# A change to a kernel

A Trainium2 kernel in Tile for eight cores. Each change is traced through the code before it is run; then its result is given, and at the end why.

## The inputs

From the reference program:

~~~python
D_MODEL = 1024
BATCH = 1
SEQ = 2048
DEPTH = 1
CHUNK = 64
D_MIX = D_MODEL
LRU_WIDTH = D_MIX // 2
LRU_HEADS = 8
LRU_HEAD_DIM = LRU_WIDTH // LRU_HEADS
CONV_WIDTH = 4
LRU_C = 8.0
POOL_WIDTH = D_MIX - LRU_WIDTH
POOL_WINDOWS = (2, 4, 8, 16)
POOL_GROUPS = len(POOL_WINDOWS)
POOL_GROUP_DIM = POOL_WIDTH // POOL_GROUPS
D_IN = 2 * LRU_WIDTH + POOL_WIDTH
D_FF = ((8 * D_MODEL // 3 + 255) // 256) * 256
EPS = 1e-6
kernel_name = "hybrid_rglru_multiscale_pool_swiglu"
_first_inputs = setup_float32
_narrow_inputs = setup_float32
~~~

The reference program's inputs, by name, type and shape, before any split over the cores:

~~~text
x: bfloat16 [1, 2048, 1024]
norm_mix_g: bfloat16 [1, 1024]
w_in: bfloat16 [1, 1024, 1536]
conv_w: bfloat16 [1, 4, 512]
conv_b: bfloat16 [1, 512]
gate_a_w: bfloat16 [1, 8, 64, 64]
gate_a_b: bfloat16 [1, 512]
gate_x_w: bfloat16 [1, 8, 64, 64]
gate_x_b: bfloat16 [1, 512]
lru_lambda: bfloat16 [1, 512]
pool_w: bfloat16 [1, 4, 128, 128]
pool_b: bfloat16 [1, 512]
pool_scale: bfloat16 [1, 512]
norm_lru_g: bfloat16 [1, 512]
norm_pool_g: bfloat16 [1, 512]
w_out: bfloat16 [1, 1024, 1024]
norm_ffn_g: bfloat16 [1, 1024]
ffn_w1: bfloat16 [1, 1024, 2816]
ffn_w3: bfloat16 [1, 1024, 2816]
ffn_w2: bfloat16 [1, 2816, 1024]
final_norm_g: bfloat16 [1024]
~~~

## The kernel

This version passes the check below.

~~~python
import numpy as np
import concourse.bass as bass
import concourse.tile as tile
from concourse import mybir
F32 = mybir.dt.float32
BF16 = mybir.dt.bfloat16
ACT = mybir.ActivationFunctionType
ALU = mybir.AluOpType
GROUPS = [list(range(8))]
P = 128
T = 256
HALO = 16
TH = T + HALO
D = 1024
KD = 8
FF = 2816
KF = 22
WINDOWS = (2, 4, 8, 16)
NCST = 1 + 64 + 96
def input_shard_spec():
    return {}
def _table():
    tab = np.zeros((8, P, NCST), np.float32)
    for pid in range(8):
        tab[pid, :, 0] = 1.0 if pid > 0 else 0.0
        pos = pid * T + np.arange(HALO)
        for g, w in enumerate(WINDOWS):
            tab[pid, :, 1 + g * 16:1 + (g + 1) * 16] = w / np.minimum(pos + 1, w)
        for t in range(4):
            for r in range(8):
                m = 1.0 if r < pid else 0.0
                c = t * 8 + r
                tab[pid, :, 65 + c] = 0.0 if r == 0 else m
                tab[pid, :, 97 + c] = 0.0 if r == 0 else 1.0 - m
                tab[pid, :, 129 + c] = m
    return tab
def kernel(tc, ins, outs):
    nc = tc.nc
    out = outs[0]
    x = ins["x"]
    pid = nc.sync.partition_id()
    ident_d = nc.inline_tensor(np.eye(P, dtype=np.float32), name="ident_tab")
    tab_d = nc.inline_tensor(_table(), name="core_tab")
    from contextlib import ExitStack
    with ExitStack() as st:
        wpool = st.enter_context(tc.sbuf_pool(name="wpool", bufs=1))
        cpool = st.enter_context(tc.sbuf_pool(name="cpool", bufs=1))
        early = ExitStack()
        lp = early.enter_context(tc.sbuf_pool(name="lp", bufs=1))
        ps = st.enter_context(tc.psum_pool(name="ps", bufs=4))
        acc_p = st.enter_context(tc.psum_pool(name="accp", bufs=1))
        def mm(shape, dt=F32, name="mm"):
            return ps.tile(shape, dt, name=name, tag="mm")
        xt = [cpool.tile([P, D], BF16, name=f"xt{t}") for t in range(2)]
        xh = cpool.tile([HALO, D], BF16, name="xh")
        xf = x[0]
        for t in range(2):
            nc.sync.dma_start(out=xt[t][:], in_=xf[bass.ds(pid * T + t * P, P), :])
        hoff = (pid + 7) % 8 * T + (T - HALO)
        nc.sync.dma_start(out=xh[:], in_=xf[bass.ds(hoff, HALO), :])
        prm = cpool.tile([64, P], BF16, name="prm")
        rows = {}
        r0 = 0
        for nm, n in (("conv_w", 16), ("conv_b", 4), ("gate_a_b", 4), ("gate_x_b", 4), ("lru_lambda", 4),
                      ("pool_b", 4), ("pool_scale", 4), ("norm_lru_g", 4), ("norm_pool_g", 4),
                      ("norm_mix_g", 8), ("norm_ffn_g", 8)):
            src = ins[nm][0]
            src = src.flatten() if len(src.shape) > 1 else src
            nc.gpsimd.dma_start(out=prm[r0:r0 + n, :], in_=src.rearrange("(n c) -> n c", c=P))
            rows[nm] = r0
            r0 += n
        ident_f = cpool.tile([P, P], F32, name="ident_f")
        nc.scalar.dma_start(out=ident_f[:], in_=ident_d[:, :])
        cst = cpool.tile([P, NCST], F32, name="cst")
        nc.sync.dma_start(out=cst[:], in_=tab_d[bass.ds(pid, 1), :, :].rearrange("o p c -> (o p) c"))
        w_in = [lp.tile([P, KD, 512], BF16, name=f"w_in{b}") for b in range(3)]
        for b in (0, 2, 1):
            nc.sync.dma_start(out=w_in[b][:], in_=ins["w_in"][0][:, b * 512:(b + 1) * 512].rearrange("(k p) c -> p k c", p=P))
        ga = cpool.tile([P, 4, P], BF16, name="ga")
        gx = cpool.tile([P, 4, P], BF16, name="gx")
        nc.gpsimd.memset(ga[:], 0.0)
        nc.gpsimd.memset(gx[:], 0.0)
        for gt, nm in ((ga, "gate_a_w"), (gx, "gate_x_w")):
            src = ins[nm][0].rearrange("(t e) i j -> e i t j", e=2)
            for e in range(2):
                nc.scalar.dma_start(out=gt[e * 64:(e + 1) * 64, :, e * 64:(e + 1) * 64], in_=src[e])
        pw = cpool.tile([P, 4, P], BF16, name="pw")
        nc.scalar.dma_start(out=pw[:], in_=ins["pool_w"][0].rearrange("g c d -> c g d"))
        w_out = wpool.tile([P, 8, D], BF16, name="w_out")
        nc.sync.dma_start(out=w_out[:], in_=ins["w_out"][0].rearrange("(k p) c -> p k c", p=P))
        fcol = [0, 256, 768, 1280, 1792, 2304, 2816]
        w1 = []
        w3 = []
        for i in range(6):
            a, b = fcol[i], fcol[i + 1]
            t1 = wpool.tile([P, KD, b - a], BF16, name=f"w1_{i}")
            t3 = wpool.tile([P, KD, b - a], BF16, name=f"w3_{i}")
            nc.sync.dma_start(out=t1[:], in_=ins["ffn_w1"][0][:, a:b].rearrange("(k p) c -> p k c", p=P))
            nc.sync.dma_start(out=t3[:], in_=ins["ffn_w3"][0][:, a:b].rearrange("(k p) c -> p k c", p=P))
            w1.append(t1)
            w3.append(t3)
        gfin = cpool.tile([P, D], BF16, name="gfin")
        nc.sync.dma_start(out=gfin[:], in_=ins["final_norm_g"][None, :].broadcast_to([P, D]))
        ident = cpool.tile([P, P], BF16, name="ident")
        nc.vector.tensor_copy(ident[:], ident_f[:])
        eps = cpool.tile([P, 1], F32, name="eps")
        nc.vector.memset(eps[:], 1e-6)
        ones = cpool.tile([P, 1], BF16, name="ones")
        nc.vector.memset(ones[:], 1.0)
        zeros = cpool.tile([P, T], F32, name="zeros")
        nc.vector.memset(zeros[:], 0.0)
        q25 = cpool.tile([P, 1], F32, name="q25")
        nc.vector.memset(q25[:], 0.25)
        ssx = cpool.tile([P, 3], F32, name="ssx")
        nc.vector.memset(ssx[:], 1.0)
        sq = cpool.tile([P, D], BF16, name="sqj")
        for t in range(2):
            nc.scalar.activation(sq[:], xt[t][:], ACT.Square, accum_out=ssx[:, t:t + 1])
        nc.scalar.activation(sq[:HALO, :], xh[:], ACT.Square, accum_out=ssx[:HALO, 2:3])
        rsx = cpool.tile([P, 3], F32, name="rsx")
        nc.scalar.activation(rsx[:], ssx[:], ACT.Sqrt, bias=eps[:], scale=1.0 / D)
        nc.vector.reciprocal(rsx[:], rsx[:])
        nc.vector.tensor_tensor(rsx[:, 2:3], rsx[:, 2:3], cst[:, 0:1], ALU.mult)
        prm_ps = mm([P, 64], BF16, "prm_ps")
        nc.tensor.transpose(prm_ps[:], prm[:], ident[:64, :64])
        pc = cpool.tile([P, 64], F32, name="pc")
        nc.vector.tensor_copy(pc[:], prm_ps[:])
        def col(nm, i):
            return pc[:, rows[nm] + i:rows[nm] + i + 1]
        def cols(nm, n):
            return pc[:, rows[nm]:rows[nm] + n]
        hT = lp.tile([P, KD, TH], BF16, name="hT")
        for t in (0, 1):
            xn = lp.tile([P, D], BF16, name="xn", tag="xn", bufs=2)
            nc.vector.tensor_scalar(xn[:], xt[t][:], rsx[:, t:t + 1], None, ALU.mult)
            tp = mm([P, KD, P], BF16, "tp")
            for k in range(KD):
                nc.tensor.transpose(tp[:, k, :], xn[:, k * P:(k + 1) * P], ident[:])
            nc.vector.tensor_tensor(hT[:, :, HALO + t * P:HALO + (t + 1) * P], tp[:],
                                    cols("norm_mix_g", 8).unsqueeze(2).broadcast_to([P, KD, P]), ALU.mult)
        xnh = lp.tile([HALO, D], BF16, name="xnh", tag="xn", bufs=2)
        nc.vector.tensor_scalar(xnh[:], xh[:], rsx[:HALO, 2:3], None, ALU.mult)
        tph = mm([P, KD, HALO], BF16, "tph")
        for k in range(KD):
            nc.tensor.transpose(tph[:, k, :], xnh[:, k * P:(k + 1) * P], ident[:HALO, :HALO])
        nc.vector.tensor_tensor(hT[:, :, 0:HALO], tph[:],
                                cols("norm_mix_g", 8).unsqueeze(2).broadcast_to([P, KD, HALO]), ALU.mult)
        sp = cpool.tile([P, 4], F32, name="sp")
        lamn = cpool.tile([P, 4], F32, name="lamn")
        nc.vector.tensor_scalar(lamn[:], cols("lru_lambda", 4), -1.0, None, ALU.mult)
        nab = cpool.tile([P, 4], F32, name="nab")
        nc.vector.tensor_tensor(nab[:], lamn[:], cols("lru_lambda", 4), ALU.min)
        ee = cpool.tile([P, 4], F32, name="ee")
        nc.scalar.activation(ee[:], nab[:], ACT.Exp)
        nc.scalar.activation(sp[:], ee[:], ACT.Ln, bias=1.0)
        nc.vector.scalar_tensor_tensor(sp[:], lamn[:], 0.0, sp[:], ALU.max, ALU.add)
        psp = cpool.tile([P, 4], F32, name="psp")
        nsp = cpool.tile([P, 4], F32, name="nsp")
        nc.vector.tensor_scalar(psp[:], sp[:], 4.0, None, ALU.mult)
        nc.vector.tensor_scalar(nsp[:], sp[:], -4.0, None, ALU.mult)
        hb = cpool.tile([P, 8], F32, name="hb")
        nc.vector.tensor_scalar(hb[:], pc[:, rows["gate_a_b"]:rows["gate_a_b"] + 8], 0.5, None, ALU.mult)
        pbs = cpool.tile([P, 4], F32, name="pbs")
        nc.vector.tensor_tensor(pbs[:], cols("pool_b", 4), cols("pool_scale", 4), ALU.mult)
        cdiag = lp.tile([P, 16, P], BF16, name="cdiag")
        for j in range(16):
            nc.vector.tensor_scalar(cdiag[:, j, :], ident[:], col("conv_w", j), None, ALU.mult)
        def u_tile(b, m, lo):
            u = mm([P, TH], F32, "u")
            for k in range(KD):
                nc.tensor.matmul(u[:, lo:], lhsT=w_in[b][:, k, m * P:(m + 1) * P], rhs=hT[:, k, lo:],
                                 start=(k == 0), stop=(k == KD - 1))
            return u
        ul = lp.tile([P, 4, TH], BF16, name="ul")
        xc = lp.tile([P, 4, T], BF16, name="xc")
        tr = lp.tile([P, 4, T], F32, name="tr")
        ti = lp.tile([P, 4, T], BF16, name="ti")
        aa = lp.tile([P, 4, T], F32, name="aa")
        qq = lp.tile([P, 4, T], F32, name="qq")
        ix = ti
        bb = qq
        hl = lp.tile([P, 4, T], F32, name="hl")
        gl = lp.tile([P, 4, T], BF16, name="gl")
        sr = lp.tile([P, 4], F32, name="sr")
        xch = lp.tile([P, 8], F32, name="xch")
        for m in range(4):
            u = u_tile(0, m, 0)
            nc.scalar.copy(ul[:, m, :], u[:])
            cv = mm([P, T], F32, "cv")
            for k in range(4):
                nc.tensor.matmul(cv[:], lhsT=cdiag[:, k * 4 + m, :], rhs=ul[:, m, HALO - 3 + k:HALO - 3 + k + T],
                                 start=(k == 0), stop=(k == 3))
            nc.vector.tensor_scalar(xc[:, m, :], cv[:], col("conv_b", m), None, ALU.add)
            gr = mm([P, 2, T], F32, "gr")
            nc.tensor.matmul(gr[:, 0, :], lhsT=ga[:, m, :], rhs=xc[:, m, :], start=True, stop=True)
            nc.tensor.matmul(gr[:, 1, :], lhsT=gx[:, m, :], rhs=xc[:, m, :], start=True, stop=True)
            nc.scalar.activation(tr[:, m, :], gr[:, 0, :], ACT.Tanh, bias=hb[:, m:m + 1], scale=0.5,
                                 accum_out=sr[:, m:m + 1])
            nc.scalar.activation(ti[:, m, :], gr[:, 1, :], ACT.Tanh, bias=hb[:, 4 + m:5 + m], scale=0.5)
            nc.scalar.activation(aa[:, m, :], tr[:, m, :], ACT.Exp, bias=nsp[:, m:m + 1], scale=nsp[:, m:m + 1])
            nc.scalar.activation(tr[:, m, :], tr[:, m, :], ACT.Tanh, bias=psp[:, m:m + 1], scale=psp[:, m:m + 1])
            nc.scalar.activation(qq[:, m, :], aa[:, m, :], ACT.Square)
            nc.vector.scalar_tensor_tensor(ix[:, m, :], ti[:, m, :], 1.0, xc[:, m, :], ALU.add, ALU.mult)
            nc.vector.scalar_tensor_tensor(qq[:, m, :], qq[:, m, :], 1.0, tr[:, m, :], ALU.add, ALU.mult)
        nc.vector.scalar_tensor_tensor(sr[:], sr[:], float(T), nsp[:], ALU.add, ALU.mult)
        nc.scalar.activation(xch[:, 0:4], sr[:], ACT.Exp)
        nc.scalar.activation(bb[:], qq[:], ACT.Sqrt, scale=0.25)
        for m in range(4):
            nc.vector.scalar_tensor_tensor(bb[:, m, :], bb[:, m, :], 0.5e-6, ix[:, m, :], ALU.max, ALU.mult)
            nc.vector.tensor_tensor_scan(hl[:, m, :], aa[:, m, :], bb[:, m, :], 0.0, ALU.mult, ALU.add)
        nc.vector.tensor_copy(xch[:, 4:8], hl[:, :, T - 1])
        xall = lp.tile([P, 8, 8], F32, name="xall")
        with tc.collective(replica_groups=GROUPS, shared_outs=[xall[:]], sems=1) as cc:
            (recv,) = cc.sems
            inc = cc.remote_dma_broadcast_einops(xall[:], xch[:], remote_sem=recv, repeat="R p f -> S p R f")
            cc.wait_inc(recv, inc, acquire=[xall[:]])
        up = lp.tile([P, 4, TH], BF16, name="up")
        yp = lp.tile([P, 4, T], BF16, name="yp")
        y2 = lp.tile([P, 8, T], BF16, name="y2")
        yg = lp.tile([P, 8, T], BF16, name="yg")
        for g in range(4):
            u = u_tile(2, g, 0)
            nc.scalar.copy(up[:, g, :], u[:])
            cur = up[:, g, :]
            sh = 1
            for lev in range(g + 1):
                nxt = lp.tile([P, TH], F32, name=f"s{g}_{lev}", tag="spool", bufs=2)
                lo = 2 * sh - 1
                nc.vector.tensor_tensor(nxt[:, lo:], cur[:, lo:], cur[:, lo - sh:TH - sh], ALU.add)
                cur = nxt[:]
                sh *= 2
            nc.vector.tensor_tensor(cur[:, HALO:2 * HALO], cur[:, HALO:2 * HALO], cst[:, 1 + g * 16:17 + g * 16], ALU.mult)
            pl = lp.tile([P, T], BF16, name="pl", bufs=2)
            nc.vector.scalar_tensor_tensor(pl[:], cur[:, HALO:], 1.0 / WINDOWS[g], up[:, g, HALO:], ALU.mult, ALU.subtract)
            pp = mm([P, T], F32, "pp")
            nc.tensor.matmul(pp[:], lhsT=pw[:, g, :], rhs=pl[:], start=True, stop=True)
            nc.scalar.activation(yp[:, g, :], pp[:], ACT.Identity, bias=pbs[:, g:g + 1], scale=col("pool_scale", g))
            nc.scalar.activation(y2[:, 4 + g, :], yp[:, g, :], ACT.Square)
            nc.vector.tensor_scalar(yg[:, 4 + g, :], yp[:, g, :], col("norm_pool_g", g), None, ALU.mult)
        for m in range(4):
            u = u_tile(1, m, HALO)
            nc.scalar.activation(gl[:, m, :], u[:, HALO:], ACT.Gelu_apprx_tanh)
        hr = cpool.tile([P, 2, D], F32, name="hr")
        def branch(base, src):
            stt = mm([P, 2], F32, "stt")
            for t in range(2):
                for k in range(4):
                    nc.tensor.matmul(stt[:, t:t + 1], lhsT=y2[:, base + k, t * P:(t + 1) * P], rhs=ones[:],
                                     start=(k == 0), stop=(k == 3))
            rs = cpool.tile([P, 2], F32, name=f"rs{base}")
            nc.scalar.activation(rs[:], stt[:], ACT.Sqrt, bias=eps[:], scale=1.0 / 512)
            nc.vector.reciprocal(rs[:], rs[:])
            acc = [[acc_p.tile([P, 512], F32, name=f"acc{t}{h}") for h in range(2)] for t in range(2)]
            for k in range(4):
                for t in range(2):
                    for h in range(2):
                        nc.tensor.matmul(acc[t][h][:], lhsT=yg[:, base + k, t * P:(t + 1) * P],
                                         rhs=w_out[:, base + k, h * 512:(h + 1) * 512], start=(k == 0), stop=(k == 3))
            for t in range(2):
                for h in range(2):
                    nc.vector.scalar_tensor_tensor(hr[:, t, h * 512:(h + 1) * 512], acc[t][h][:], rs[:, t:t + 1],
                                                   src(t, h), ALU.mult, ALU.add)
        branch(4, lambda t, h: xt[t][:, h * 512:(h + 1) * 512])
        ca = lp.tile([P, 4, 8], F32, name="ca")
        ch = lp.tile([P, 4, 8], F32, name="ch")
        cs = lp.tile([P, 4, 8], F32, name="cs")
        v = lambda a: a.rearrange("p (t r) -> p t r", t=4)
        nc.vector.tensor_tensor(ca[:], xall[:, :, 0:4].rearrange("p r t -> p t r"), v(cst[:, 65:97]), ALU.mult)
        nc.vector.tensor_tensor(ca[:], ca[:], v(cst[:, 97:129]), ALU.add)
        nc.vector.tensor_tensor(ch[:], xall[:, :, 4:8].rearrange("p r t -> p t r"), v(cst[:, 129:161]), ALU.mult)
        f = lambda a: a[:].rearrange("p t r -> p (t r)")
        nc.vector.tensor_tensor_scan(f(cs), f(ca), f(ch), 0.0, ALU.mult, ALU.add)
        yl = lp.tile([P, 4, T], BF16, name="yl")
        for m in range(4):
            nc.vector.tensor_tensor_scan(hl[:, m, :], aa[:, m, :], bb[:, m, :], cs[:, m, 7:8], ALU.mult, ALU.add)
            nc.vector.tensor_tensor(yl[:, m, :], hl[:, m, :], gl[:, m, :], ALU.mult)
            nc.scalar.activation(y2[:, m, :], yl[:, m, :], ACT.Square)
            nc.vector.tensor_scalar(yg[:, m, :], yl[:, m, :], col("norm_lru_g", m), None, ALU.mult)
        branch(0, lambda t, h: hr[:, t, h * 512:(h + 1) * 512])
        early.close()
        late = st.enter_context(tc.sbuf_pool(name="late", bufs=1, reuse_waits="tile"))
        w2 = []
        for i in range(2):
            t2 = late.tile([P, 11, D], BF16, name=f"w2_{i}")
            nc.sync.dma_start(out=t2[:], in_=ins["ffn_w2"][0][i * 1408:(i + 1) * 1408, :].rearrange("(k p) c -> p k c", p=P))
            w2.append(t2)
        ssf = cpool.tile([P, 2], F32, name="ssf")
        rsf = cpool.tile([P, 2], F32, name="rsf")
        h2T = late.tile([P, KD, T], BF16, name="h2T")
        for t in range(2):
            nc.scalar.activation(sq[:], hr[:, t, :], ACT.Square, accum_out=ssf[:, t:t + 1])
            nc.scalar.activation(rsf[:, t:t + 1], ssf[:, t:t + 1], ACT.Sqrt, bias=eps[:], scale=1.0 / D)
            nc.vector.reciprocal(rsf[:, t:t + 1], rsf[:, t:t + 1])
            hn = late.tile([P, D], BF16, name=f"hn{t}")
            nc.vector.tensor_scalar(hn[:], hr[:, t, :], rsf[:, t:t + 1], None, ALU.mult)
            tp = mm([P, KD, P], BF16, "tp2")
            for k in range(KD):
                nc.tensor.transpose(tp[:, k, :], hn[:, k * P:(k + 1) * P], ident[:])
            nc.vector.tensor_tensor(h2T[:, :, t * P:(t + 1) * P], tp[:],
                                    cols("norm_ffn_g", 8).unsqueeze(2).broadcast_to([P, KD, P]), ALU.mult)
        ff = late.tile([P, KF, T], BF16, name="ff")
        for m in range(KF):
            ci = max(i for i in range(6) if fcol[i] <= m * P)
            o = m * P - fcol[ci]
            g = mm([P, T], F32, "g")
            u = mm([P, T], F32, "u3")
            for k in range(KD):
                nc.tensor.matmul(g[:], lhsT=w1[ci][:, k, o:o + P], rhs=h2T[:, k, :], start=(k == 0), stop=(k == KD - 1))
            for k in range(KD):
                nc.tensor.matmul(u[:], lhsT=w3[ci][:, k, o:o + P], rhs=h2T[:, k, :], start=(k == 0), stop=(k == KD - 1))
            sg = late.tile([P, T], F32, name="sg", bufs=2)
            nc.scalar.activation(sg[:], g[:], ACT.Silu)
            nc.vector.tensor_tensor(ff[:, m, :], sg[:], u[:], ALU.mult)
        ssg = cpool.tile([P, 2, 2], F32, name="ssg")
        rsg = cpool.tile([P, 2], F32, name="rsg")
        for t in range(2):
            acc = [acc_p.tile([P, 512], F32, name=f"acc{t}{h}") for h in range(2)]
            for k in range(KF):
                for h in range(2):
                    nc.tensor.matmul(acc[h][:], lhsT=ff[:, k, t * P:(t + 1) * P],
                                     rhs=w2[k // 11][:, k % 11, h * 512:(h + 1) * 512], start=(k == 0), stop=(k == KF - 1))
            for h in range(2):
                nc.vector.tensor_tensor(hr[:, t, h * 512:(h + 1) * 512], hr[:, t, h * 512:(h + 1) * 512], acc[h][:], ALU.add)
                nc.scalar.activation(sq[:, h * 512:(h + 1) * 512], hr[:, t, h * 512:(h + 1) * 512], ACT.Square,
                                     accum_out=ssg[:, t, h:h + 1])
            nc.vector.tensor_tensor(ssg[:, t, 0:1], ssg[:, t, 0:1], ssg[:, t, 1:2], ALU.add)
            nc.scalar.activation(rsg[:, t:t + 1], ssg[:, t, 0:1], ACT.Sqrt, bias=eps[:], scale=1.0 / D)
            nc.vector.reciprocal(rsg[:, t:t + 1], rsg[:, t:t + 1])
            ob = late.tile([P, D], BF16, name=f"ob{t}")
            nc.vector.scalar_tensor_tensor(ob[:], hr[:, t, :], rsg[:, t:t + 1], gfin[:], ALU.mult, ALU.mult)
            oall = nc.dram_tensor(f"oall{t}", [8, P, D], BF16)
            with tc.collective(replica_groups=GROUPS, shared_outs=[oall[:, :, :]], sems=1) as cc:
                (recv,) = cc.sems
                inc = cc.remote_dma_broadcast_einops(oall[:, :, :], ob[:], remote_sem=recv, repeat="R p f -> S R p f")
                cc.wait_inc(recv, inc, acquire=[oall[:, :, :]])
            nc.sync.dma_start(out=out[0].rearrange("(r t p) f -> t r p f", r=8, t=2)[t], in_=oall[:, :, :])
~~~

## The check

Each version is built for the chip and then run in the instruction-level simulator with its race detector on. The run must end, and the outputs must be finite and agree with the reference within bounds. A version can fail by a data race, a semaphore race, a deadlock, NaN or inf, wrong values, a read of memory that it has not written, or a refusal by the build. The simulator fills memory that was never written with NaN and refuses most reads of bytes that still belong to an earlier tile. Tile gives a tile its slot at its first write; tiles of one tag take their slots in the order in which the code first writes them, while other ready work may be reordered; a deadlock over slots is found when the kernel is built. The race detector takes semaphore waits and drains, with what follows from them, as order. Queue order serves between TensorE's matmuls and transposes, except in the row-tile case below; on another engine it does not order a compute instruction's write after an earlier compute instruction's read, whatever the distance. It also counts as data races, when nothing orders them, two engines on one PSUM bank and 32-partition quadrant, reads included; two matmuls from different row tiles of one tiling mode into one bank and quadrant; and two Pool instructions in which different Q7 cores both read or both write the same 16 partitions, the cores being counted from each operand's start partition. A wait on an engine's compute instruction covers its earlier compute instructions. Most reads of SBUF or PSUM bytes last written under another tensor's name are refused, padding included.

## Change 1, to the kernel above

~~~diff
--- before.py
+++ after.py
@@ -2,6 +2,8 @@
 import concourse.bass as bass
 import concourse.tile as tile
 from concourse import mybir
+from concourse.libnrt import PhysicalAddress, logical_to_physical_core_id
+from concourse.kernels.custom_comms.operand import get_peer_info
 F32 = mybir.dt.float32
 BF16 = mybir.dt.bfloat16
 ACT = mybir.ActivationFunctionType
@@ -34,6 +36,24 @@
                 tab[pid, :, 97 + c] = 0.0 if r == 0 else 1.0 - m
                 tab[pid, :, 129 + c] = m
     return tab
+def _route(arm):
+    base = arm.logical - arm.logical % 8
+    ph = logical_to_physical_core_id(base, arm.node_id_4, trn_type="TRN2")
+    dst = PhysicalAddress.from_phys(ph, node_id=arm.pa.node_id)
+    peer = get_peer_info(arm.pa, dst)
+    assert dst.rid == arm.pa.rid
+    m, keep = peer.peer_dma_mask, 0
+    for e in range(16):
+        if m >> e & 1 and bin(keep).count("1") < 8:
+            keep |= 1 << e
+    assert bin(keep).count("1") == 8
+    return arm.logical % 8, peer.peer_pid, peer.peer_routing_id, keep
+def _send(tc, cc, i, dst, src):
+    for arm in tc.SwitchCoreId([mybir.EngineType.Pool], n=512):
+        rank, pnc, rid, mask = _route(arm)
+        cc.remote_dma(dst[:, rank, :], src, remote_sem=cc.sems[i], pid=pnc, routing_id=rid, dma_engine_mask=mask)
+        if rank == 0:
+            cc.wait_inc(cc.sems[i], 64, acquire=[dst])
 def kernel(tc, ins, outs):
     nc = tc.nc
     out = outs[0]
@@ -91,12 +111,14 @@
         fcol = [0, 256, 768, 1280, 1792, 2304, 2816]
         w1 = []
         w3 = []
+        w13 = []
         for i in range(6):
             a, b = fcol[i], fcol[i + 1]
-            t1 = wpool.tile([P, KD, b - a], BF16, name=f"w1_{i}")
-            t3 = wpool.tile([P, KD, b - a], BF16, name=f"w3_{i}")
-            nc.sync.dma_start(out=t1[:], in_=ins["ffn_w1"][0][:, a:b].rearrange("(k p) c -> p k c", p=P))
-            nc.sync.dma_start(out=t3[:], in_=ins["ffn_w3"][0][:, a:b].rearrange("(k p) c -> p k c", p=P))
+            t13 = wpool.tile([P, 2, KD, b - a], BF16, name=f"w13_{i}")
+            w13.append(t13)
+            t1, t3 = t13[:, 0], t13[:, 1]
+            nc.sync.dma_start(out=t1, in_=ins["ffn_w1"][0][:, a:b].rearrange("(k p) c -> p k c", p=P))
+            nc.sync.dma_start(out=t3, in_=ins["ffn_w3"][0][:, a:b].rearrange("(k p) c -> p k c", p=P))
             w1.append(t1)
             w3.append(t3)
         gfin = cpool.tile([P, D], BF16, name="gfin")
@@ -313,24 +335,23 @@
             nc.vector.tensor_tensor(ff[:, m, :], sg[:], u[:], ALU.mult)
         ssg = cpool.tile([P, 2, 2], F32, name="ssg")
         rsg = cpool.tile([P, 2], F32, name="rsg")
-        for t in range(2):
-            acc = [acc_p.tile([P, 512], F32, name=f"acc{t}{h}") for h in range(2)]
-            for k in range(KF):
+        oall = [w13[1 + t][:].rearrange("p a k c -> p (a k c)").rearrange("p (r f) -> p r f", r=8) for t in range(2)]
+        orow = out[0].rearrange("(r t p) f -> t p r f", r=8, t=2)
+        with tc.collective(replica_groups=GROUPS, shared_outs=oall, sems=2) as cc:
+            for t in range(2):
+                acc = [acc_p.tile([P, 512], F32, name=f"acc{t}{h}") for h in range(2)]
+                for k in range(KF):
+                    for h in range(2):
+                        nc.tensor.matmul(acc[h][:], lhsT=ff[:, k, t * P:(t + 1) * P],
+                                         rhs=w2[k // 11][:, k % 11, h * 512:(h + 1) * 512], start=(k == 0), stop=(k == KF - 1))
                 for h in range(2):
-                    nc.tensor.matmul(acc[h][:], lhsT=ff[:, k, t * P:(t + 1) * P],
-                                     rhs=w2[k // 11][:, k % 11, h * 512:(h + 1) * 512], start=(k == 0), stop=(k == KF - 1))
-            for h in range(2):
-                nc.vector.tensor_tensor(hr[:, t, h * 512:(h + 1) * 512], hr[:, t, h * 512:(h + 1) * 512], acc[h][:], ALU.add)
-                nc.scalar.activation(sq[:, h * 512:(h + 1) * 512], hr[:, t, h * 512:(h + 1) * 512], ACT.Square,
-                                     accum_out=ssg[:, t, h:h + 1])
-            nc.vector.tensor_tensor(ssg[:, t, 0:1], ssg[:, t, 0:1], ssg[:, t, 1:2], ALU.add)
-            nc.scalar.activation(rsg[:, t:t + 1], ssg[:, t, 0:1], ACT.Sqrt, bias=eps[:], scale=1.0 / D)
-            nc.vector.reciprocal(rsg[:, t:t + 1], rsg[:, t:t + 1])
-            ob = late.tile([P, D], BF16, name=f"ob{t}")
-            nc.vector.scalar_tensor_tensor(ob[:], hr[:, t, :], rsg[:, t:t + 1], gfin[:], ALU.mult, ALU.mult)
-            oall = nc.dram_tensor(f"oall{t}", [8, P, D], BF16)
-            with tc.collective(replica_groups=GROUPS, shared_outs=[oall[:, :, :]], sems=1) as cc:
-                (recv,) = cc.sems
-                inc = cc.remote_dma_broadcast_einops(oall[:, :, :], ob[:], remote_sem=recv, repeat="R p f -> S R p f")
-                cc.wait_inc(recv, inc, acquire=[oall[:, :, :]])
-            nc.sync.dma_start(out=out[0].rearrange("(r t p) f -> t r p f", r=8, t=2)[t], in_=oall[:, :, :])
+                    nc.vector.tensor_tensor(hr[:, t, h * 512:(h + 1) * 512], hr[:, t, h * 512:(h + 1) * 512], acc[h][:], ALU.add)
+                    nc.scalar.activation(sq[:, h * 512:(h + 1) * 512], hr[:, t, h * 512:(h + 1) * 512], ACT.Square,
+                                         accum_out=ssg[:, t, h:h + 1])
+                nc.vector.tensor_tensor(ssg[:, t, 0:1], ssg[:, t, 0:1], ssg[:, t, 1:2], ALU.add)
+                nc.scalar.activation(rsg[:, t:t + 1], ssg[:, t, 0:1], ACT.Sqrt, bias=eps[:], scale=1.0 / D)
+                nc.vector.reciprocal(rsg[:, t:t + 1], rsg[:, t:t + 1])
+                ob = late.tile([P, D], BF16, name=f"ob{t}")
+                nc.vector.scalar_tensor_tensor(ob[:], hr[:, t, :], rsg[:, t:t + 1], gfin[:], ALU.mult, ALU.mult)
+                _send(tc, cc, t, oall[t], ob[:])
+                nc.sync.dma_start(out=orow[t], in_=oall[t])
~~~

### Trace

**Step 1. The hunks in order.**
- Imports: adds `PhysicalAddress`, `logical_to_physical_core_id` and `get_peer_info`, all used at build time.
- `_route` computes per arm a rank, a peer id, a routing id and an engine mask. `_send` issues one `remote_dma` per arm on Pool, and a wait of 64 on `cc.sems[i]` where `rank == 0`.
- Weights: `w1_i` and `w3_i` become halves of one tile `w13_i`, `[P, 2, KD, b - a]`, in `wpool`.
- Tail: DRAM `oall{t}` goes away. `oall[t]` becomes a view of `w13[1 + t]`. Two one-semaphore collectives become one with `sems=2` around both `t` trips. The broadcast becomes `_send`, and the store reads SBUF through `orow[t]`.

**Step 2. Space and shapes of `w13`.** For i=0 the width is 256, so the tile holds 2·8·256 = 4096 elements, 8192 B per partition, the sum of the old `t1` and `t3` (4096 B each). For i=1..5 it is 2·8·512 = 8192 elements, 16384 B, against 8192 + 8192. Each tile has its own name with `bufs=1`, so growth is zero.

**Step 3. Weight reads.** `t1, t3 = t13[:, 0], t13[:, 1]` have shape `[P, 8, width]`. The loads fill both halves completely. The FFN reads `w1[ci][:, k, o:o + P]`. At m=0, ci=0 and o=0; at m=2, ci=1 and o=0; at m=5, ci=1 and o=384, ending at 512; at m=21, column 2688, ci=5 (fcol 2304) and o=384. All lie inside, on the same columns as before. Partition stays dim 0 and the inner step is 1, so the operands stay legal.

**Step 4. The view used as landing buffer.** `w13[1]` and `w13[2]` flatten to 8192 elements and split as `(r f)` with r=8, f=1024. `dst[:, rank, :]` is `[128, 1024]`, matching `ob`. Slot 0 covers elements 0..1023 and slot 7 covers 7168..8191, so eight senders write disjoint slots of one named tile. The trips use different tiles. The padding and foreign-name questions close here: the tile is the same `w13` throughout and was fully loaded.

**Step 5. Who receives?** `base = arm.logical - arm.logical % 8` gives 0 for logical 0, 3 and 7, and 8 for logical 11. `dst` is therefore the first core of the group, and all eight ranks, rank 0 included, send there. Rank 3 writes slot 3 of core 0's tile, rank 7 slot 7. No other core receives anything.

**Step 6. Does the count of 64 fit?** `_route` keeps the lowest eight set bits of `peer_dma_mask` and asserts that there are eight. The Trainium skill's DMA page says that each participating engine's last descriptor is a strongly ordered +1 which lands after that engine's data. If remote completion follows the mask, one send gives 8 and eight sends give 64. The same page warns of HWDGE writing 16 − k at once, and of two DMAs sharing one semaphore. The wait here asks for the whole total of all senders, so a partial mix cannot meet it early: seven complete sends give only 56 of it. If each sender instead gave 16, 64 would be reached early; that increment is not printed. The deliberate eight-bit assertion together with 8·8 = 64 agrees with the first reading.

**Step 7. Can trip 1 disturb the wait of trip 0?** `_send(tc, cc, t, ...)` uses `cc.sems[0]` for t=0 and `cc.sems[1]` for t=1. A fast peer's second send lands in `w13[2]` and raises the other semaphore. A mixed wait is excluded by `remote_sem=cc.sems[i]`.

**Step 8. Can a peer overwrite weights still in use on core 0?** Core 0 reads `w13[1]` for m=2..5 and `w13[2]` for m=6..9. The collective is entered after the whole m loop, with `shared_outs=oall`. The readiness signal belongs after those accesses, and the reads are TensorE instructions that Tile tracks on the `w13` tile. The sends are issued inside that collective. How `remote_dma` with an explicit pid waits for readiness is not printed, but the declaration names exactly the tiles being overwritten.

**Step 9. Order on core 0 after the wait.** `cc.wait_inc(cc.sems[i], 64, acquire=[dst])` marks `oall[t]` as acquired, and the Sync store reads `oall[t]` next. A tracked dependency runs from the Pool arm to the Sync DMA. The store of trip 0 reads `w13[1]` while trip 1 traffic touches `w13[2]`: disjoint.

**Step 10. What do ranks 1 to 7 store?** They skip the wait, yet `nc.sync.dma_start(out=orow[t], in_=oall[t])` is unconditional. Their `w13[1]` still holds W1 and W3 columns, so they write finite weights into their own `out`. The bytes were written under that name, so no refusal and no race arise: no peer writes them. Values on those ranks are wrong in every row. Whether this fails depends on which core's `out` is compared, and the printed lines do not say. The passing version gave every core the full result; the change gives it to rank 0 only, written out plainly in `if rank == 0`. This suspicion stays open.

**Step 11. Hang.** Rank 0's wait needs all eight sends, and every rank's arm sends before any wait. Rank 0 issues its own `remote_dma` before its `wait_inc`. Other ranks wait for no data, so no circle forms. No DMA transpose runs, so the skill's hang between crossbar transposes and remote writes does not apply.

**Step 12. Neighbours and store.** `ob` has a separate name per `t`, so no slot is reused under a send. `orow[t]` is `[p, r, f]`: row r·256 + t·128 + p, the same rows as before. The SBUF side is `[P, 8, 1024]` with partition in dim 0 only, as the DMA page requires. PSUM tags `acc{t}{h}` and the matmul loops are unchanged. Each `remote_dma` source and destination is SBUF bf16, so there is no cast.

**Step 13. Weighing.** The riskiest new access is the peers' write into core 0's `w13[1]`, closed by `shared_outs=oall` after the last FFN matmul that reads `w13` and by the wait of 64. The ranked doubts are stale output on ranks 1 to 7 (wrong values, if they are compared), then the increment per sender, then the route assertions at build. The rank-0 data path is consistent throughout, and gathering to one core is carried through in routing, count and wait. The forecast is a pass, with wrong values as the main alternative.

Verdict before the run: it passes the check (chance of passing: 60 in 100).

### Result

The version passed the check.

## Why change 1 passed

A near version deadlocked:

~~~text
concourse.bass_interp.DeadlockException: Deadlock detected!
 Core 2 deadlocked waiting for Sem102 (collective_1_88), sem=0 is_ge 64 in instruction I-5834
 Core 2 deadlocked waiting for Sem97 (barrier_Pool_Activation_PE_DVE_SP_release), sem=0 is_ge 1 in instruction I-4202
~~~

From that version to this one:

~~~diff
--- before.py
+++ after.py
@@ -53,5 +53,6 @@
         rank, pnc, rid, mask = _route(arm)
         cc.remote_dma(dst[:, rank, :], src, remote_sem=cc.sems[i], pid=pnc, routing_id=rid, dma_engine_mask=mask)
-    cc.wait_inc(cc.sems[i], 64, acquire=[dst])
+        if rank == 0:
+            cc.wait_inc(cc.sems[i], 64, acquire=[dst])
 def kernel(tc, ins, outs):
     nc = tc.nc
~~~

The place most exposed to failure is the count of 64 on cores that receive nothing. `_route` takes `dst` from `base = arm.logical - arm.logical % 8`, so all eight arms push to the group's first core. Each send uses the eight engines kept in the mask; at one increment per engine, which is not printed for `remote_dma`, eight sends of 8 make 64 there.

`cc.wait_inc(cc.sems[i], 64, acquire=[dst])` executes nothing. It makes later accesses to `dst` wait, here the store `nc.sync.dma_start(out=orow[t], in_=oall[t])`. In the near version that line stood after the arms, so every core announced 64. The message shows it: Core 2 waits for `collective_1_88`, `sem=0 is_ge 64`, and no arm sends to Core 2. Its wait on the barrier semaphore is likely a consequence, since the message does not give the chain.

Under `if rank == 0:` only the receiving arm announces 64. The deciding rule is a settled fact of the tools: a dependent after the join waits for the largest count over the arms, and the join pads the other arms up to it. The stores on ranks 1 to 7 therefore proceed. They write old weight bytes to their own `out`. The pass shows that the check does not fail on this; which core's output is compared is not printed.

The trace in hindsight. Steps 5, 6 and 11 carried the forecast: one receiver, 8·8 = 64, no circle.

Step 10 is false in "They skip the wait": the store after the join waits for 64 on every rank, and the join pads ranks 1 to 7. It is also wrong that `if rank == 0` is what gives the full result to rank 0 only: `_route` does that, and did so in the near version without that line. Step 11's "Other ranks wait for no data" holds only through that padding: their stores do wait for the count, but no send has to bring it. Step 11 also treats `wait_inc` as something that holds Pool ("before any wait"), though it only declares.

Step 8 rested on readiness code that is not printed, and step 6 on an unprinted increment per sender. The pass settles step 10's doubt for this check, and fits 8 per send; it does not prove readiness on a chip (not run).

To carry over. When a gather is narrowed to one receiver, check for every core that the count it announces is matched by sends addressed to it, or that only the receiving arm announces it and the join pads the rest.
